# A change to a kernel

A Trainium2 kernel in raw Bass. Each change is traced through the code before it is run; then its result is given, and at the end why.

## The inputs

From the reference program:

~~~python
D_MODEL = 1024
BATCH = 1
SEQ = 256
DEPTH = 1
GRID_W = 64
CTX_LEN = 256
HEAD_DIM = 64
N_Q_HEADS = 8
N_KV_HEADS = 2
Q_PER_KV = N_Q_HEADS // N_KV_HEADS
ATTN_WIDTH = N_Q_HEADS * HEAD_DIM
KV_WIDTH = N_KV_HEADS * HEAD_DIM
WINDOW = 128
BLOCK = 128
ROPE_BASE = 10000.0
ROPE_PAIRS = HEAD_DIM // 4
CONV_WIDTH = D_MODEL // 2
CONV_K = 3
PEER_HEADS = 8
PEER_KEY_DIM = 256
PEER_N_KEYS = 128
PEER_N_EXPERTS = PEER_N_KEYS * PEER_N_KEYS
PEER_TOPK = 16
PEER_CHUNK = 128
N_MOD = 6
EPS = 1e-6
NEG_INF = -1e30
PROJ_SIZES = (ATTN_WIDTH, KV_WIDTH, KV_WIDTH, CONV_WIDTH, CONV_WIDTH, CONV_WIDTH, D_MODEL, D_MODEL)
PROJ_WIDTH = sum(PROJ_SIZES)
PROJ_SPLITS = tuple(int(s) for s in np.cumsum(PROJ_SIZES)[:-1])
KV_START = ATTN_WIDTH
KV_END = ATTN_WIDTH + 2 * KV_WIDTH
CHUNK = 64
N_META = 16
Q_BLOCK = 128
MLA_HEADS = 8
MLA_Q_RANK = 384
MLA_KV_RANK = 256
MLA_NOPE = 128
MLA_ROPE = 64
MLA_V = 128
ROPE_HALF = MLA_ROPE // 2
ROPE_THETA = 10000.0
GLA_HEADS = 4
GLA_DV = D_MODEL
def setup_inputs(seed=0):
    out = dict(first_inputs(seed))
    for name, value in second_inputs(seed + 1).items():
        if name != "x":
            out[name + "_2"] = value
    return out
def setup_inputs(seed=0):
    import zlib
    import numpy as np
    out = dict(_drawn_inputs(seed))
    spreads = {}
    factors = {'attn_sink': 5.771,
     'mla_q_norm_2': 8.0,
     'mla_kv_norm_2': 7.13,
     'qn_nope_2': 8.0,
     'qn_pe_2': 8.0,
     'kn_nope_2': 8.0,
     'kn_pe_2': 8.0,
     'gla_norm_2': 30.064,
     'gla_b_a_2': 3.889,
     'norm_ffn_2': 8.0}
    for name, (base, spread) in spreads.items():
        noise = np.random.default_rng([zlib.crc32(name.encode()), seed]).standard_normal(out[name].shape)
        drawn = base * np.exp(spread * noise) if base else spread * noise
        out[name] = jnp.asarray(drawn.astype(out[name].dtype))
    for name, factor in factors.items():
        out[name] = (out[name] * factor).astype(out[name].dtype)
    return out
~~~

## The kernel

This version passes the check below. Parts that the changes do not touch are left out, as marked.

~~~python
import math
import numpy as np
import concourse.bass as bass
from concourse import mybir
F32 = mybir.dt.float32
F32R = mybir.dt.float32r
U32 = mybir.dt.uint32
ALU = mybir.AluOpType
ACT = mybir.ActivationFunctionType
AX_X = mybir.AxisListType.X
P = 128
D = 1024
KD = D // P
T = 256
NT = T // P
CTX = 256
META = 16
TM = T + META
EPS = 1e-6
NEG = -1.0e30
HEAD = 64
GROUP = 4
WINDOW = 128
HEADS = 8
# ... lines 25 to 27 left out
LEVELS = 7
RING = 4
UNIT = KD * P
# ... lines 31 to 38 stand in the diff
MOD_ACC = 8
B_STAT = (3, 7)
B_SCORE = (4, 5)
B_PT = 6
# ... lines 43 to 63 left out
    at, n = {}, 0
# ... lines 65 to 80 left out
    ga, gv = w_in[:, 2304:3328], w_in[:, 3328:4352]
# ... lines 82 to 84 left out
    part = lambda i: w2[:, c[i]:c[i + 1]]
# ... lines 86 to 108 left out
    at, n = unit_table()
# ... lines 110 to 121 left out
    at, n = {}, 0
    for key, size in table:
        at[key] = (n, size)
# ... lines 125 to 142 left out
        first = i % (2 * half) < half
# ... lines 144 to 150 left out
        "iota": np.tile(np.arange(P), (P, 1)), "token": np.tile(i[:, None], (1, 64)),
# ... lines 152 to 154 left out
    place = np.where((i % HEAD < 32)[:, None], pos[None, :] // 64, pos[None, :] % 64).astype(f32)
# ... lines 156 to 160 left out
    first = {"rot": rotation(16), "cos": np.cos(angle), "sin": np.sin(angle),
             "mask": mask.transpose(1, 0, 2).reshape(P, -1)}
# ... lines 163 to 184 left out
        self.unit, self.ready, self.pairs, self.rows, self.cols = unit, ready, pairs, rows, cols
        self.engine, self.take = engine, take
        self.start, self.stop = True, True
        self.each = ()
def build(nc, stream, xc, metaT, vectors, common, consts1, consts2, keys1, keys2, w_a2, out):
    units, n_units = unit_table()
    top = [(nc.sbuf_base + 31) // 32 * 8]
    def place(name, shape, dtype=F32, at=None):
        size = math.prod(shape[1:])
        where = top[0] if at is None else at
        t = nc.alloc_sbuf_tensor_at(name, shape, dtype, offset=4 * where)
        if at is None:
            top[0] += (size + 7) // 8 * 8
        return t, where
    ring, _ = place("ring", [P, RING, UNIT])
    resid, _ = place("resid", [P, KD, T])
# ... lines 201 to 209 stand in the diff
    con, _ = place("con", [P, n_con])
    mod, _ = place("mod", [P, 48, 2])
    scale1, _ = place("scale1", [P, KD, 2])
    scale2, _ = place("scale2", [P, KD])
    small, _ = place("small", [P, 32])
    half_gate, _ = place("half_gate", [P, KD])
# ... lines 216 to 223 stand in the diff
    def v_(name, i=0, n=1):
        a = vec_at[name][0] + i
        return vec[:, a:a + n]
# ... lines 227 to 229 left out
    ident, blk64, iota, ones = c_("ident"), c_("blk64"), c_("iota"), onesbuf[:, :]
# ... lines 231 to 233 left out
        def take(self, *shape):
            n = math.prod(shape)
            a = self.at
            self.at += n
            assert self.at <= self.n, (self.at, self.n)
            ap = self.t[:, a:a + n]
            if len(shape) == 2:
                ap = ap.rearrange("p (a b) -> p a b", a=shape[0])
            if len(shape) == 3:
                ap = ap.rearrange("p (a b c) -> p a b c", a=shape[0], b=shape[1])
            return ap
    gates_dram = {b: nc.dram_tensor(f"gates{b}", (P, P, P), F32, kind="Internal").ap() for b in (1, 2)}
    ps = nc.alloc_psum_tensor("ps", [P, 8, 512], F32)
    sems = {}
    def S(name):
        if name not in sems:
            sems[name] = nc.alloc_semaphore(name)
        return sems[name]
    def wait(eng, name, value):
        if value > 0:
            eng.wait_ge(S(name), value)
# ... lines 255 to 257 left out
    for unit in range(n_units):
# ... lines 259 to 263 left out
    def arrival(unit):
        return ring_full[place_of[unit]], 16 * nth_there[unit]
    def slot(unit):
        p = place_of[unit]
        return ring[:, p, :] if p < RING else s_area[:, (p - RING) * UNIT:(p - RING + 1) * UNIT]
# ... lines 269 to 286 left out
    G1.at = 3 * 2 * HALF
# ... lines 288 to 290 left out
    A2 = Space(arena, P * T)
# ... lines 292 to 297 left out
    hin, n2, sq2 = named("hin", KD, TM), A2.take(KD, TM), A2.take(KD, TM)
    cq_b, cqn, ckv_b, ckvn = named("cq", 3, T), A2.take(3, T), A2.take(2, TM), A2.take(2, TM)
    kpe_raw, kpe_n, kpe_rot = A2.take(TM), A2.take(TM), A2.take(TM)
    qnope, qnope_n = named("qnope", HEADS, T), named("qnope_n", HEADS, T)
    qpe, qpe_rot = named("qpe", 4, T), A2.take(4, T)
# ... lines 303 to 312 left out
    la, lb = G2.take(GLA_HEADS, TM), G2.take(GLA_HEADS, TM)
    silu_g = G2.take(KD, T)
    SA = Space(s_area, NT * HEADS * 2 * P)
# ... lines 316 to 321 stand in the diff
        out = []
        for shape in sizes:
# ... lines 324 to 345 left out
    acts = arena
    K = Space(gbuf, 10240)
# ... lines 348 to 351 left out
    gate_sum = K.take(2, 4)
    K.at = (K.at + 7) // 8 * 8
    picks_pos, _ = place("picks_pos", [P, 64], U32, at=gbuf_at + K.at)
# ... lines 355 to 370 stand in the diff
    def tile(group, unit, ready, pairs, rows, cols, engine, take):
        t = Tile(unit, ready, pairs, rows, cols, engine, take)
        if engine:
            taken[engine] += 1
        t.n, t.seq, t.bank = len(tiles), taken.get(engine, 0), len(tiles) % NPROJ
        tiles.append(t)
        group_of.setdefault(group, []).append(t.n)
    def std_pairs(unit, rhs, k=KD, at=0):
        return [(slot(unit)[:, at + i * P:at + (i + 1) * P], rhs[:, i]) for i in range(k)]
    def take_copy(dst):
        def f(kind, eng, src):
            return eng.copy(dst, src) if kind == "act" else eng.tensor_copy(dst, src)
        return f
    def take_func(dst, func):
        def f(kind, eng, src):
            return eng.activation(dst, src, func)
        return f
    def take_gate(dst):
        def f(kind, eng, src):
            return eng.activation(dst, src, ACT.Tanh, scale=0.5)
        return f
    def take_times(dst, other, scalar=None):
        def f(kind, eng, src):
            if scalar is None:
                return eng.tensor_tensor(dst, src, other, ALU.mult)
            return eng.scalar_tensor_tensor(dst, src, scalar, other, ALU.mult, ALU.mult)
        return f
    MOD_BANKS = (4, 5, 6, 7)
# ... lines 399 to 439 left out
    def v_pairs(u, src, t, n):
        return [(src[:, k, t:t + n], slot(u)[:, k * P:(k + 1) * P]) for k in range(KD)]
# ... lines 442 to 448 left out
        for _ in range((0, 2, 2, 1)[j]):
# ... lines 450 to 463 left out
        def f(kind, eng, src):
            chain(eng.tensor_tensor(z_b[:, i, :], src, gc_b[:, i, :], ALU.mult), eng)
            w = lambda tap: v_("conv_w", tap * 4 + i)
            chain(eng.tensor_scalar(conv_b[:, i, :], z_b[:, i, :], w(1), None, ALU.mult), eng)
            chain(eng.scalar_tensor_tensor(conv_b[:, i, 1:T], z_b[:, i, 0:T - 1], w(0), conv_b[:, i, 1:T],
                                           ALU.mult, ALU.add), eng)
            return eng.scalar_tensor_tensor(conv_b[:, i, 0:T - 1], z_b[:, i, 1:T], w(2), conv_b[:, i, 0:T - 1],
                                            ALU.mult, ALU.add)
# ... lines 472 to 496 left out
        def f(kind, eng, src):
            if n == 0:
                eng.wait_ge(S("taken_act"), sig1_taken)
            return eng.scalar_tensor_tensor(mixed[:, n, :], sga[:, n, :], 1.0, src, ALU.add, ALU.mult)
        return f
    def add_take(dst, gate, tmp):
        def f(kind, eng, src):
            chain(eng.scalar_tensor_tensor(tmp, gate, 1.0, src, ALU.add, ALU.mult), eng)
            return eng.tensor_tensor(dst, dst, tmp, ALU.add)
# ... lines 506 to 523 left out
        def f(kind, eng, src):
            dst = resid[:, n, :]
            if scalar is None:
                return eng.scalar_tensor_tensor(dst, src, 0.5, dst, ALU.mult, ALU.add)
            return eng.scalar_tensor_tensor(dst, src, scalar(n), dst, ALU.mult, ALU.add)
# ... lines 529 to 533 left out
    def group2(key, dst, ready, rhs, n, engine="act", k=KD, per=1, make=take_copy, width=None):
# ... lines 535 to 550 left out
    for i, u in enumerate(units["uq"]):
        for s in range(2):
            m = 2 * i + s
            dst = qnope[:, m, :] if m < HEADS else qpe[:, m - HEADS, :]
# ... lines 555 to 558 left out
    KT2 = [(0, P), (P, P), (T, META)]
    for half, u in enumerate(units["ukv_v"]):
        for t, (a, n) in enumerate(KT2):
# ... lines 562 to 571 stand in the diff
    gates2_taken = taken["act"]
    def wo_mla_take(n):
        def f(kind, eng, src):
            if n == 0:
                eng.wait_ge(S("taken_act"), gates2_taken)
            return eng.scalar_tensor_tensor(mixed2[:, n, :], sgate_a[:, n, :], 1.0, src, ALU.add, ALU.mult)
# ... lines 578 to 598 left out
    def pe_tiles(pe, numbers):
        for n in numbers:
            t = tiles[n]
            pe.wait_ge(S(arrival(t.unit)[0]), arrival(t.unit)[1])
            if t.ready:
                wait(pe, *t.ready)
            before = tiles[n - NPROJ] if n >= NPROJ else t
            if before.engine and n >= NPROJ:
                wait(pe, "taken_" + before.engine, before.seq)
            last = len(t.pairs) - 1
            for i, (lhs, rhs) in enumerate(t.pairs):
                for name in t.each:
                    wait(pe, name, i + 1)
                mm = pe.matmul(ps[0:t.rows, t.bank, 0:t.cols], lhs, rhs, start=(t.start and i == 0),
                               stop=(t.stop and i == last))
            mm.then_inc(S("tile_done"), 1)
    def take_tiles(kind, eng, numbers):
        for n in numbers:
            t = tiles[n]
            for m in weigh_at.get(n, ()):
                weigh_mod(kind, eng, m)
            if t.engine == kind:
                eng.wait_ge(S("tile_done"), n + 1)
                t.take(kind, eng, ps[0:t.rows, t.bank, 0:t.cols]).then_inc(S("taken_" + kind), 1)
# ... lines 623 to 632 stand in the diff
            self.each = each
            self.src = src
# ... lines 635 to 651 left out
        def act(self, eng):
            for r in self.ready:
                wait(eng, *r)
            for k in range(self.steps):
# ... lines 656 to 658 left out
                if self.each:
                    wait(eng, *self.each(k))
                eng.activation(self.squares[:, a, 0:self.cols], self.src[:, a, :], ACT.Square).then_inc(S("norm_squared"), 1)
            for g in range(len(self.groups)):
                eng.wait_ge(S("norm_inverted"), self.g0 + g + 1)
                r = self.root[:, (self.g0 + g) % 2, 0:self.cols]
# ... lines 665 to 670 stand in the diff
            for g, group in enumerate(self.groups):
                wait(eng, "norm_inverted", self.g0 + g - 1)
                bank = B_STAT[(self.g0 + g) % 2]
                for i, k in enumerate(group):
                    if self.each:
                        eng.wait_ge(S("norm_squared"), self.s0 + k + 1)
                    mm = eng.matmul(ps[:, bank, 0:self.cols], self.lhs, self.squares[:, k, 0:self.cols],
                                    start=(i == 0), stop=(i == len(group) - 1))
# ... lines 679 to 684 stand in the diff
                eng.wait_ge(S("norm_summed"), self.g0 + g + 1)
                chain(eng.tensor_scalar(r, ps[:, B_STAT[(self.g0 + g) % 2], 0:self.cols], 1.0 / self.width, EPS,
                                        ALU.mult, ALU.add), eng)
                eng.reciprocal(r, r).then_inc(S("norm_inverted"), 1)
            for r in self.ready:
                wait(eng, *r)
            n = len(self.groups)
            invert(0)
            for g in range(n):
# ... lines 694 to 700 left out
                for k in self.groups[g]:
                    ins = eng.scalar_tensor_tensor(self.dst(k), self.src[:, k, :], self.gain(k), root, ALU.mult, ALU.mult)
                    if self.done_each:
                        ins.then_inc(S(self.done_each), 1)
# ... lines 705 to 735 left out
    def early_hi(act, b, half, table="wq"):
        unit, h = units[f"{table}{b}"][0] + half // 2, halves(b, table) + half
# ... lines 738 to 742 left out
    def early_lo(dve, b, half, table="wq"):
        unit, h = units[f"{table}{b}"][0] + half // 2, halves(b, table) + half
# ... lines 745 to 748 left out
        def f(act, k):
            if k == KD - 2:
                early_hi(act, b, 0)
                early_hi(act, b, 1)
            if k == KD - 1:
                early_hi(act, b, 2)
# ... lines 755 to 757 left out
        def f(dve, root):
            for k in range(KD + ENTER_LAG):
                if k < KD:
                    dve.scalar_tensor_tensor(h_full[:, k, :], resid[:, k, :], gain(k), root, ALU.mult, ALU.mult)\
                       .then_inc(S("peer_in"), 1)
                j = k - ENTER_LAG
                if j < 0:
                    continue
                dve.wait_ge(S("hsplit_hi"), (b - 1) * KD + j + 1)
                hi, lo = hsplit[:, 0, j, :].bitcast(F32), hsplit[:, 1, j, :]
                if b == 1:
                    ins = dve.scalar_tensor_tensor(lo, h_full[:, j, :], mod[:, 24 + j, 0:1], hi, ALU.add, ALU.subtract)
                else:
                    ins = dve.tensor_tensor(lo, h_full[:, j, :], hi, ALU.subtract)
                ins.then_inc(S("hsplit_ready"), 1)
# ... lines 773 to 883 left out
    norm_ckv = Norm(ckv_b, sq2, 2, TM, [[0, 1]], ones, 256, rs2, [("norm_summed", 5)],
                    lambda k: v_("kv_norm", k), dst=lambda k: ckvn[:, k, :], done="ckv_ready")
    kpe3 = kpe_raw.rearrange("p (a t) -> p a t", a=1)
# ... lines 887 to 895 stand in the diff
                    [("o_gla_ready", 4), ("norm_summed", 27)], lambda k: v_("gla_norm", k % 2),
                    dst=lambda k: og_n[:, k, :], done="og_normed")
    ffn_taken = tiles[group_of["w_out"][-1]].seq
    norm_ffn = Norm(resid[:, :, :], sq2, KD, T, [list(range(KD))], ones, D, rs2, [],
                    None, apply=enter_peer(2, lambda k: v_("norm_ffn", k)), before_square=before_square(2),
                    each=lambda k: ("taken_dve", ffn_taken - KD + k + 1))
    rope_count = [0]
    class Rope:
        def __init__(self, items, n, rot, cos, sin, ready, tmp, done, taken=None):
# ... lines 905 to 957 left out
        def __init__(self, items, n_keys, key_tiles, scale, probs, pt, fill, ready, outs, step=None):
# ... lines 959 to 1085 left out
    for h in range(HEADS):
        outs2.append((region(h), attn2[:, h, :]))
        rows = slice((h % 2) * 64, (h % 2) * 64 + 64)
        for t in range(NT):
            q = slice(t * P, (t + 1) * P)
            items2.append(dict(
# ... lines 1092 to 1095 left out
                copy=h if t == NT - 1 else None, wait_out=h - 1))
    att2 = Attention(items2, TM, KT2, 192 ** -0.5, probs2, pt2,
                     pieces([group_of["gate_a"][4:], group_of["gate_b"]], len(items2)),
                     [("kn_ready", 1), ("rope2_ready", 2), ("taken_act", v2_taken)], outs2,
                     step=dict(pe=lambda eng, i: pe_gla_level(eng, i - 1), dve=lambda eng, i: dve_gla_level(eng, i),
                               act=lambda eng, i: act_gla_level(eng, i + 1)))
# ... lines 1102 to 1107 stand in the diff
                pe.wait_ge(S("gla_logit_taken"), 1)
            pe.matmul(ps[:, 4 + h % 3, 0:TM], wa2_b[0:16, h * P:(h + 1) * P], ga_b[0:16, :], start=True,
                      stop=True).then_inc(S("gla_logit"), 1)
    def dve_gla_decay(dve):
        dve.wait_ge(S("taken_act"), ga_taken)
# ... lines 1113 to 1135 left out
        act.activation(lb, lb, ACT.Exp, scale=-1.0).then_inc(S("gla_e"), 1)
        act.wait_ge(S("gla_e"), 1)
        act.activation(lb, lb, ACT.Ln, bias=1.0).then_inc(S("gla_log"), 1)
# ... lines 1139 to 1168 left out
        dist = t * LEVELS + n
# ... lines 1170 to 1183 left out
        src = ps[:, GLA_BANK, :].rearrange("p (h i) -> p h i", h=GLA_HEADS)
# ... lines 1185 to 1187 left out
        ins = dve.tensor_tensor(atmp, src, mask, ALU.mult)
# ... lines 1189 to 1191 left out
    def act_gla_level(act, m):
# ... lines 1193 to 1195 left out
        if n < LEVELS:
# ... lines 1197 to 1199 left out
            act.activation(gd, gd, ACT.Exp, scale=-1.0).then_inc(S("gla_fade"), 1)
    def pe_gla_level(pe, m):
# ... lines 1202 to 1204 left out
        wait(pe, "gla_kept", m)
# ... lines 1206 to 1208 left out
        mm.then_inc(S("gla_pair"), 1)
    def pe_gla_out(pe):
# ... lines 1211 to 1213 left out
        for h in range(GLA_HEADS):
            pe.transpose(ps[0:META, 3, h * P:(h + 1) * P], kdec[0][:, h, :], ident)
        for h in range(GLA_HEADS):
            mm = pe.transpose(ps[:, 6, h * P:(h + 1) * P], kdec[1][:, h, :], ident)
# ... lines 1218 to 1224 stand in the diff
            src = 2 if n == 0 else 0
            for h in range(GLA_HEADS):
                bank = 3 if h < 2 else 7
                mm = pe.matmul(ps[:, bank, (h % 2) * 256:(h % 2 + 1) * 256], kdecT[n][0:rows, h, :],
                               gv[0:rows, src, h * 256:(h + 1) * 256], start=True, stop=True)
            mm.then_inc(S("gla_state"), 1)
# ... lines 1231 to 1233 left out
        for t in range(NT):
            for h in range(GLA_HEADS):
                for e in range(2):
# ... lines 1237 to 1241 left out
                    if x % 4 == 3:
                        mm.then_inc(S("gla_o"), 1)
# ... lines 1244 to 1257 left out
    def act_gla_out(act):
        act.wait_ge(S("gla_turned"), 1)
        act.copy(kdecT[0][0:META, :, :], ps[0:META, 3, :].rearrange("p (h d) -> p h d", h=GLA_HEADS))
        act.copy(kdecT[1], ps[:, 6, :].rearrange("p (h d) -> p h d", h=GLA_HEADS)).then_inc(S("gla_turned_copied"), 1)
# ... lines 1262 to 1273 left out
        return pe.matmul(ps[:, bank, 0:T], w_lo, m_both[:, 0, :], start=False, stop=stop)
    UB = 4
# ... lines 1276 to 1282 stand in the diff
    TAKE_SLOT = 2 * TURN_UNIT + 4
    NQ = 16
    BEFORE = {"wq": 0, "u": NQ, "v": NQ + P}
    PER_BLOCK = NQ + 2 * P
    def halves(b, table):
        return ((b - 1) * PER_BLOCK + BEFORE[table]) * 2
    def banks_freed(b, table):
        return (b - 1) * (NQ + P + 4) + BEFORE[table]
    def peer_pe_scores(pe, b):
        pe.wait_ge(S("u_bank_free"), banks_freed(b, "u") + 4)
        pe.wait_ge(S(f"keys_loaded{b}"), 16)
        for t in range(NT):
            for j in range(16):
                bank = (4 if t == 0 else 0) + j // 4
                mm = pe.matmul(ps[:, bank, (j % 4) * P:(j % 4 + 1) * P],
                               q_area[:, j * T + t * P:j * T + (t + 1) * P], keys_area[:, j, :], start=True, stop=True)
                if j % 4 == 3:
                    mm.then_inc(S("peer_scored"), 1)
    def peer_act_scores(act, b):
        for m in range(8):
            t, n = m // 4, m % 4
# ... lines 1304 to 1310 stand in the diff
            eng.wait_ge(S("u_bank_free"), i * per + (banks_freed(b, table) + s + 1))
        if kind == "act":
            eng.wait_ge(S(arrival(unit)[0]), i * (16 * per // RING) + arrival(unit)[1])
        for half in range(2):
            hslot = (h0 + half) % HLRING
            raw = slot(unit)[:, half * HALF:(half + 1) * HALF]
            if kind == "pe":
                eng.wait_ge(S("split_hi"), i * 2 * per + (h0 + half + 1))
                eng.wait_ge(S("split_lo"), i * 2 * per + (h0 + half + 1))
                for n in range(KD // 2):
# ... lines 1321 to 1325 left out
                    mm = passes(eng, ps[:, s % 4, 0:T], w, m, k == 0, k == KD - 1)
                mm.then_inc(S("split_used"), 1)
            if kind == "act" and 2 * s + half >= ready:
                eng.wait_ge(S("split_used"), i * 2 * per + (h0 + half + HLRING * b - HLRING + 1))
                eng.copy(hl[:, hslot, 0, :], raw).then_inc(S("split_hi"), 1)
            if kind == "dve" and 2 * s + half >= ready:
                eng.wait_ge(S("split_hi"), i * 2 * per + (h0 + half + 1))
                eng.tensor_tensor(hl[:, hslot, 1, :], raw, hl[:, hslot, 0, :].bitcast(F32), ALU.subtract)\
# ... lines 1334 to 1340 stand in the diff
            for s in range(UB):
                u_unit(kind, eng, b, i, s, table=table)
    def load_gelu(act, b):
        act.activation(small[:, 15 + b:16 + b], v_("sink"), ACT.Gelu)
    def take_unit(eng, b, i, s, per=4, table="u"):
        eng.wait_ge(S("split_used"), i * 2 * per + (halves(b, table) + HLRING * b + 2 * s + 2))
        dst, func = (acts, ACT.Gelu) if table == "u" else (q_area, ACT.Copy)
        eng.activation(dst[:, ds(i * (per * T) + s * T, T)], ps[:, s % 4, 0:T], func).then_inc(S("u_bank_free"), 1)
    def topk_part(eng, i, q, n):
        t, h = i // 2, (i % 2) * ITEMS + q
        scores = s_area[:, t * 2048 + h * 256:t * 2048 + (h + 1) * 256]
        at = slice(q * TOPK, q * TOPK + 8)
        at8 = slice(q * TOPK + 8, (q + 1) * TOPK)
        both = [(x, scores[:, x * P:(x + 1) * P], tmpbuf[:, x * P:(x + 1) * P]) for x in range(2)]
# ... lines 1355 to 1375 left out
        if n == 6:
            eng.max(best[:, at], keybuf[:, :])
        if n == 7:
            eng.max_index(picks_pos[:, at], best[:, at], keybuf[:, :])
# ... lines 1380 to 1386 stand in the diff
    def lookup_part(eng, b, i, n):
        best = picks_best[:, i, :].rearrange("p (m k) -> p m k", k=TOPK)
        g4 = gates[:, i, :].rearrange("p (m k) -> p m k", k=TOPK)
        row = slice(i % 2 * 64, i % 2 * 64 + 64)
# ... lines 1391 to 1395 left out
        if n == 1:
            eng.tensor_scalar(rank1, pos_f, 1.0 / TOPK, -15.0 / 32, ALU.mult, ALU.add)
            eng.drain()
# ... lines 1399 to 1440 left out
        late = gates[:, 2:4, :].rearrange("p a b -> p (a b)")
# ... lines 1442 to 1444 left out
    def pool_scatter(pool, b):
# ... lines 1446 to 1448 left out
        for i in range(2):
            pool.wait_ge(S("picks_ready"), 2 * (b - 1) + i + 1)
            for head in range(ITEMS):
                wait(pool, "scattered", 16 * sent)
# ... lines 1453 to 1461 left out
    PER_ZERO = P * P // ZEROS // ZERO_PARTS
    def zero_part(eng, b, n):
# ... lines 1464 to 1520 stand in the diff
        at = s % GATE_RING
        dve.wait_ge(S(f"gates_in{at}"), i * 16 + 16 * ((b - 1) * N_IT + s // GATE_RING + 1))
        c = ds(i * (UB * T) + s * T, P)
        dve.tensor_tensor(acts[:, c], acts[:, c], gring[:, at, :], ALU.mult).then_inc(S("gate_applied"), 1)
    def v_loop(kind, eng, b):
        v_first = units[f"v{b}"][0]
        def last_banks(pe):
            for half in range(2):
                for s in (UB - 2, UB - 1):
                    h = halves(b, "v") + 2 * s + half
                    pe.wait_ge(S("split_hi"), (N_IT - 1) * 2 * UB + h + 1)
                    pe.wait_ge(S("split_lo"), (N_IT - 1) * 2 * UB + h + 1)
                for n in range(KD // 2):
                    for s in (UB - 2, UB - 1):
                        hslot = (halves(b, "v") + 2 * s + half) % HLRING
                        w = [hl[:, hslot, x, n * P:(n + 1) * P] for x in range(2)]
                        mm = wide_passes(pe, half * KD // 2 + n, w[0], w[1], csplit[:, s % CRING, :, :], False, s == UB - 1)
# ... lines 1538 to 1547 stand in the diff
                c = ds(i * (UB * T) + s * T, T)
                if kind == "act":
                    eng.wait_ge(S(arrival(unit)[0]), i * 16 + arrival(unit)[1])
                for half in range(2):
                    hslot = (h0 + half) % HLRING
                    part = slice(half * HALF, (half + 1) * HALF)
                    if kind == "act":
                        eng.wait_ge(S("split_used"), i * 2 * UB + (h0 + half + HLRING * b - HLRING + 1))
# ... lines 1556 to 1571 stand in the diff
                            w = [hl[:, hslot, x, n * P:(n + 1) * P] for x in range(2)]
                            mm = wide_passes(eng, half * KD // 2 + n, w[0], w[1], csplit[:, cslot, :, :],
                                             first and s == 0, False)
# ... lines 1575 to 1584 stand in the diff
        if kind == "pe":
            last_banks(eng)
    def peer_pe(pe, b):
        u_unit("pe", pe, b, 0, 0, first=True, table="wq")
        pe.wait_ge(S("peer_in"), KD * b)
        pe.drain().then_inc(S("split_used"), HLRING - EARLY)
# ... lines 1591 to 1597 left out
        u_loop("pe", pe, b, 1, TURN_UNIT // UB)
        for s in range(TURN_UNIT // UB * UB, P):
# ... lines 1600 to 1613 stand in the diff
        enter_act(act, b)
        for s in range(UB):
# ... lines 1616 to 1621 left out
        take_unit(act, b, NQ // UB, -1, table="wq")
        early_hi(act, b, 3, "u")
# ... lines 1624 to 1641 stand in the diff
            u_unit("dve", dve, b, 0, s, table="wq", ready=EARLY)
        u_loop("dve", dve, b, 1, NQ // UB, table="wq")
        for half in range(HLRING):
            early_lo(dve, b, half, "u")
        dve.wait_ge(S("peer_s_copied"), 8 * b)
        def between(n):
            i, step = divmod(n, ROUND_SLOTS)
            if i < ROUNDS and step < ITEMS * ITEM_SLOTS:
                topk_part(dve, i, *divmod(step, ITEM_SLOTS))
            elif i < ROUNDS:
# ... lines 1652 to 1666 stand in the diff
            src = ps[:, k, part * T:(part + 1) * T]
            if b == 1:
# ... lines 1669 to 1671 left out
        for k in range(KD + 1):
            half, n = divmod(k, KD // 2)
            if k < KD:
                if n < KD // 2 - 1:
                    dve.wait_ge(S("bank_final"), (b - 1) * (KD - 2) + half * (KD // 2 - 1) + n + 1)
                else:
                    dve.wait_ge(S("split_used"), used - 2 + 2 * half)
# ... lines 1679 to 1925 left out
~~~

## The check

Each version is built for the chip and then run in the instruction-level simulator with its race detector on. The run must end, and the outputs must be finite and agree with the reference within bounds. A version can fail by a data race, a semaphore race, a deadlock, NaN or inf, wrong values, a read of memory that it has not written, or a refusal by the build. The simulator fills memory that was never written with NaN and refuses most reads of bytes that still belong to an earlier tile.

## Change 1, to the kernel above

~~~diff
--- before.py
+++ after.py
@@ -31,8 +31,11 @@
 HALF = UNIT // 2
 HLRING = 4
 CRING = 4
-GRING = 4
-ACT_HOT = 4
+HOT_RING = 3
+PER_GROUP = 4
+N_GROUPS = P // PER_GROUP
+LATE = 12
+FIRST_LATE = P - LATE
 GATE_RING = 4
 ZEROS = 512
 NPROJ = 3
@@ -201,9 +204,12 @@
     s_area, _ = place("s_area", [P, NT * HEADS * 2 * P])
     arena, _ = place("arena", [P, P * T])
     gbuf, gbuf_at = place("gbuf", [P, 10240])
+    keybuf, _ = place("keybuf", [P, 2 * P])
+    tmpbuf, _ = place("tmpbuf", [P, 2 * P])
+    place("late_rest", [P, 4 * P])
     hl, _ = place("hl", [P, HLRING, 2, HALF], F32R, at=gbuf_at)
     hsplit, _ = place("hsplit", [P, 2, KD, T], F32R, at=gbuf_at + 2 * HLRING * HALF)
-    csplit, _ = place("csplit", [P, CRING, 2, T], F32R, at=gbuf_at + 2 * HLRING * HALF + 2 * KD * T)
+    csplit, _ = place("csplit", [P, CRING, 2, T], F32R, at=gbuf_at + 2 * HLRING * HALF)
     vec_at, n_vec = offsets(VECS)
     con_at, n_con = offsets(CONSTS)
     vec, _ = place("vec", [P, n_vec])
@@ -216,8 +222,6 @@
     twice_w, _ = place("twice_w", [P, 2, KD])
     onesbuf, _ = place("onesbuf", [P, P])
     topbuf, _ = place("topbuf", [P, 2, TOPK])
-    keybuf, _ = place("keybuf", [P, 2 * P])
-    tmpbuf, _ = place("tmpbuf", [P, 2 * P])
     gring, _ = place("gring", [P, GATE_RING, P])
     zeros, _ = place("zeros", [P, ZEROS])
     assert top[0] * 4 <= nc.sbuf_usable_end, (top[0] * 4, nc.sbuf_usable_end)
@@ -316,6 +320,7 @@
     sgate_a, sgate_b = SA.take(KD, T), SA.take(KD, T)
     gq, gk = A2.take(GLA_HEADS, T), A2.take(GLA_HEADS, TM)
     gv = A2.take(3, D)
+    gv_rows = A2.take(2, TM)
     assert hin.shape[1] * TM >= 4 * GLA_HEADS * P and P == T // 2
     def over(first, *sizes):
         at = arena_at(first)
@@ -355,16 +360,14 @@
     picks_key, _ = place("picks_key", [P, 2, 64], U32, at=gbuf_at + K.at + 64)
     picks_at, _ = place("picks_at", [P, 2, 64], U32, at=gbuf_at + K.at + 192)
     K.take(320)
+    late, _ = place("late", [P, LATE, P], at=gbuf_at + K.at)
+    assert K.at + LATE * P <= 10240 + 8 * P
     hit = s_area[:, 0:64 * TOPK].rearrange("p (c a) -> p c a", a=TOPK)
     KINDS = 5
-    sel = s_area[:, 1024:1024 + KINDS * P].rearrange("p (c t) -> p c t", c=KINDS)
-    hot1 = gbuf[:, 0:GRING * 8 * P].rearrange("p (r t i) -> p r t i", r=GRING, t=8)
-    hot2 = gbuf[:, GRING * 8 * P:2 * GRING * 8 * P].rearrange("p (r t i) -> p r t i", r=GRING, t=8)
     H = Space(s_area, NT * HEADS * 2 * P)
-    H.take(1664)
-    first_rows = [H.take(P) for _ in range(3)]
-    hot_dist = [H.take(ACT_HOT, P) for _ in range(2)]
-    first_rows += [H.take(P) for _ in range(5)]
+    hot1 = H.take(HOT_RING, PER_GROUP, P)
+    hot2 = H.take(HOT_RING, PER_GROUP, P)
+    sel = H.take(KINDS, P)
     tiles = []
     taken = {"act": 0, "dve": 0}
     group_of = {}
@@ -562,10 +565,16 @@
             pairs = [(ckvn[:, k, a:a + n], slot(u)[:, k * 512:(k + 1) * 512]) for k in range(2)]
             tile("ukv_v", u, None, pairs, n, 512, "act", take_copy(v2[0:n, t, half * 512:(half + 1) * 512]))
     v2_taken = taken["act"]
+    def gv_take(i):
+        def f(kind, eng, src):
+            wait(eng, "gv_turned", i - 1)
+            return eng.copy(gv_rows[:, i % 2, :], src)
+        return f
+    gv_tile, gv_seq = [], []
     for i, u in enumerate(units["gv"]):
-        for t, (a, n) in enumerate(KT2):
-            tile("gv", u, None, v_pairs(u, n2, a, n), n, P, "act", take_copy(gv[0:n, t, i * P:(i + 1) * P]))
-    gv_taken = taken["act"]
+        tile("gv", u, None, std_pairs(u, n2), P, TM, "act", gv_take(i))
+        gv_tile.append(len(tiles) - 1)
+        gv_seq.append(taken["act"])
     group2("gg", silu_g, None, nT, T, make=lambda d: take_func(d, ACT.Silu))
     group2("gate_a", sgate_a, None, nT, T, make=take_gate)
     group2("gate_b", sgate_b, None, nT, T, make=take_gate)
@@ -623,10 +632,40 @@
     def pieces(group, parts):
         n = group_of[group] if isinstance(group, str) else [m for g in group for m in g]
         return [n[len(n) * i // parts:len(n) * (i + 1) // parts] for i in range(parts)]
+    GV_GROUPS = ((0,), (1,), (), (2,), (3,), (), (4,), (5,), (), (6,), (7,), ())
+    GV_HALF = 4
+    def pe_gv_turn(pe, i):
+        pe.wait_ge(S("taken_act"), gv_seq[i])
+        if i == GV_HALF:
+            pe.wait_ge(S("gv_kept"), 1)
+        for t, (a, n) in enumerate(KT2):
+            mm = pe.transpose(ps[0:n, 4 + t, i % GV_HALF * P:(i % GV_HALF + 1) * P], gv_rows[:, i % 2, a:a + n], ident)
+        mm.then_inc(S("gv_turned"), 1)
+    def act_gv_keep(act, half):
+        act.wait_ge(S("gv_turned"), GV_HALF * (half + 1))
+        for t, (a, n) in enumerate(KT2):
+            ins = act.copy(gv[0:n, t, half * 512:(half + 1) * 512], ps[0:n, 4 + t, :])
+        ins.then_inc(S("gv_kept"), 1)
+    def gv_fill(kind, eng, g):
+        for i in GV_GROUPS[g]:
+            if kind == "pe":
+                pe_tiles(eng, gv_tile[i:i + 1])
+                if i:
+                    pe_gv_turn(eng, i - 1)
+            else:
+                take_tiles("act", eng, gv_tile[i:i + 1])
+                if i == GV_HALF:
+                    act_gv_keep(eng, 0)
+        if g == len(GV_GROUPS) - 1:
+            if kind == "pe":
+                pe_gv_turn(eng, len(gv_tile) - 1)
+            else:
+                act_gv_keep(eng, 1)
     norm_count = [0, 0, 0]
     class Norm:
         def __init__(self, src, squares, n, cols, groups, lhs, width, root, ready, gain, dst=None, done=None, apply=None, fill=None,
-                     each=None, done_each=None, before_square=None):
+                     each=None, done_each=None, before_square=None, beside=None):
+            self.beside = beside
             self.before_square = before_square
             self.fill = fill
             self.done_each = done_each
@@ -665,6 +704,8 @@
                 eng.sqrt(r, r).then_inc(S("norm_rooted"), 1)
                 if self.fill:
                     take_tiles("act", eng, self.fill[g])
+                if self.beside:
+                    self.beside("act", eng, g)
         def pe(self, eng):
             if not self.each:
                 eng.wait_ge(S("norm_squared"), self.s0 + 1)
@@ -679,6 +720,8 @@
                 mm.then_inc(S("norm_summed"), 1)
                 if self.fill:
                     pe_tiles(eng, self.fill[g])
+                if self.beside:
+                    self.beside("pe", eng, g)
         def dve(self, eng):
             def invert(g):
                 r = self.root[:, (self.g0 + g) % 2, 0:self.cols]
@@ -887,9 +930,9 @@
     norm_kpe = Norm(kpe3, sq2, 1, TM, [[0]], blk64, 64, rs2, [("norm_summed", 6)],
                     lambda k: v_("kn_pe"), dst=lambda k: kpe_n, done="kpe_ready")
     norm_qn = Norm(qnope, sq2, HEADS, T, flat_groups(HEADS), ones, P, rs2, [("taken_act", uq_taken), ("norm_summed", 7)],
-                   lambda k: v_("qn_nope"), dst=lambda k: qnope_n[:, k, :], done="qn_ready", fill=pieces("gv", 12)[:HEADS])
+                   lambda k: v_("qn_nope"), dst=lambda k: qnope_n[:, k, :], done="qn_ready", beside=gv_fill)
     norm_qpe = Norm(qpe, sq2, 4, T, flat_groups(4), blk64, 64, rs2, [("norm_summed", 15)],
-                    lambda k: v_("qn_pe"), dst=lambda k: qpe[:, k, :], done="qpe_ready", fill=pieces("gv", 12)[HEADS:])
+                    lambda k: v_("qn_pe"), dst=lambda k: qpe[:, k, :], done="qpe_ready", beside=lambda kind, eng, g: gv_fill(kind, eng, HEADS + g))
     norm_kn = Norm(knope, sq2, HEADS, TM, flat_groups(HEADS), ones, P, rs2, [("taken_act", uk_taken), ("norm_summed", 19)],
                    lambda k: v_("kn_nope"), dst=lambda k: knope_n[:, k, :], done="kn_ready", fill=pieces([group_of["gg"][4:], group_of["gate_a"][:4]], HEADS))
     norm_gla = Norm(o_gla, sq2, KD, T, [[2 * h, 2 * h + 1] for h in range(GLA_HEADS)], ones, 256, rs2,
@@ -1102,6 +1145,7 @@
     GLA_BANK = 3
     def pe_gla_decay(pe):
         pe.wait_ge(S("taken_act"), ga_taken)
+        pe.wait_ge(S("gv_kept"), 2)
         pe.wait_ge(S("wa2_loaded"), 16)
         for h in range(GLA_HEADS):
             if h == 3:
@@ -1218,7 +1262,7 @@
         mm.then_inc(S("gla_turned"), 1)
         pe_tiles(pe, group_of["wo_mla"][1:2])
         pe.wait_ge(S("gla_turned_copied"), 1)
-        pe.wait_ge(S("taken_act"), gv_taken)
+        pe.wait_ge(S("gv_kept"), 2)
         pe.wait_ge(S("norm_inverted"), 27)
         for n in range(2):
             rows = META if n == 0 else P
@@ -1276,7 +1320,7 @@
     N_IT = P // UB
     ITEMS = 4
     ROUNDS = NT * HEADS // ITEMS
-    ITEM_SLOTS, LOOK_SLOTS = 10, 18
+    ITEM_SLOTS, LOOK_SLOTS = 9, 18
     ROUND_SLOTS = ITEMS * ITEM_SLOTS + LOOK_SLOTS
     EXP_LAG = 2
     TURN_UNIT = ROUNDS * ROUND_SLOTS // 2 + 1
@@ -1304,7 +1348,7 @@
             act.wait_ge(S("peer_scored"), (b - 1) * 8 + m + 1)
             act.copy(s_area[:, t * 2048 + n * 512:t * 2048 + (n + 1) * 512],
                      ps[:, (4 if t == 0 else 0) + n, :]).then_inc(S("peer_s_copied"), 1)
-    def u_unit(kind, eng, b, i, s, per=4, extra=None, first=False, table="u", ready=0):
+    def u_unit(kind, eng, b, i, s, per=4, extra=None, first=False, table="u", ready=0, take=True):
         unit = units[f"{table}{b}"][0] + s
         h0 = halves(b, table) + 2 * s
         if kind == "pe":
@@ -1334,7 +1378,7 @@
                    .then_inc(S("split_lo"), 1)
             if kind == "dve" and extra:
                 extra(2 * s + half)
-        if kind == "act" and not (first and s < 2):
+        if kind == "act" and take and not (first and s < 2):
             take_unit(eng, b, i, s - 2, per, table)
     def u_loop(kind, eng, b, it0, it1, table="u"):
         with eng.Fori(it0, it1) as i:
@@ -1380,7 +1424,7 @@
             eng.match_replace(tmpbuf[:, :], best[:, at], keybuf[:, :], NEG)
         if n == 8:
             eng.max(best[:, at8], tmpbuf[:, :])
-        if n == 9:
+            eng.drain()
             eng.max_index(picks_pos[:, at8], best[:, at8], tmpbuf[:, :])
         eng.drain()
     ROUND = 1.5 * 2.0 ** 23
@@ -1464,57 +1508,70 @@
         rows = gates_dram[b].rearrange("j i t -> j (i t)")[:, n * PER_ZERO * ZEROS:(n + 1) * PER_ZERO * ZEROS]
         wide = zeros[:, :].rearrange("p (o n) -> p o n", o=1).broadcast_to([P, PER_ZERO, ZEROS])
         eng.dma_start(rows.rearrange("j (o n) -> j o n", o=PER_ZERO), wide).then_inc(S(f"zeroed{b}"), 16)
-    NG = P // 8
-    HOT_AHEAD = 2
+    FIRST_STEP = FIRST_LATE - 1
+    STEPS = LATE
+    def groups_of(step):
+        return [g for g in range(N_GROUPS) if g * STEPS // N_GROUPS == step]
+    def on_act(g):
+        return 1 + g % 2
     def base(b):
-        return (b - 1) * (NG + GRING)
-    def dve_hots(dve, b, g, slot_):
-        if g < 2:
-            dve.wait_ge(S("split_used"), halves(b, "u") + HLRING * b + 2 * P - 3 + g)
-        else:
-            dve.wait_ge(S("e_ready"), base(b) + g + 1)
-        c = slice(g * 8, g * 8 + 8)
-        dve.tensor_tensor(hot1[:, slot_, :, :], sel[:, 0, c].rearrange("p (t o) -> p t o", o=1).broadcast_to([P, 8, P]),
-                          iota.rearrange("p (o i) -> p o i", o=1).broadcast_to([P, 8, P]), ALU.is_equal)
-        if g == 1:
-            dve.wait_ge(S("e_ready"), base(b) + g + 1)
-        for t in range(ACT_HOT, 8):
-            ins = dve.tensor_scalar(hot2_row(g, t), iota, sel[:, 1, g * 8 + t:g * 8 + t + 1],
-                                    sel[:, 2, g * 8 + t:g * 8 + t + 1], ALU.is_equal, ALU.mult)
+        return (b - 1) * N_GROUPS
+    def hot_slot_free(eng, b, g):
+        if g >= HOT_RING:
+            eng.wait_ge(S("e_ready"), base(b) + g - HOT_RING + 1)
+    def dve_hots(dve, b, g):
+        hot_slot_free(dve, b, g)
+        at = g * PER_GROUP
+        c = slice(at, at + PER_GROUP)
+        dve.tensor_tensor(hot1[:, g % HOT_RING, :, :],
+                          sel[:, 0, c].rearrange("p (t o) -> p t o", o=1).broadcast_to([P, PER_GROUP, P]),
+                          iota.rearrange("p (o i) -> p o i", o=1).broadcast_to([P, PER_GROUP, P]), ALU.is_equal)
+        for t in range(on_act(g), PER_GROUP):
+            ins = dve.tensor_scalar(hot2[:, g % HOT_RING, t, :], iota, sel[:, 1, at + t:at + t + 1],
+                                    sel[:, 2, at + t:at + t + 1], ALU.is_equal, ALU.mult)
         ins.then_inc(S("hots_dve"), 1)
-    def hot2_row(g, t):
-        return first_rows[t] if g == 0 else hot2[:, g % GRING, t, :]
-    def act_hots(act, b, g, slot_):
+    def act_hots(act, b, g):
         if g == 0:
             act.wait_ge(S("sel_taken"), b)
-        dist = hot_dist[slot_ % 2]
-        one = lambda c, t: sel[:, c, g * 8 + t:g * 8 + t + 1]
-        for t in range(ACT_HOT):
-            ins = act.activation(dist[:, t, :], iota, ACT.Abs, bias=one(3, t))
+        hot_slot_free(act, b, g)
+        one = lambda c, t: sel[:, c, g * PER_GROUP + t:g * PER_GROUP + t + 1]
+        row = lambda t: hot2[:, g % HOT_RING, t, :]
+        for t in range(on_act(g)):
+            ins = act.activation(row(t), iota, ACT.Abs, bias=one(3, t))
         ins.then_inc(S("hot_dist_ready"), 1)
-        act.wait_ge(S("hot_dist_ready"), g + ((b - 1) * NG + 1))
-        if g > 0:
-            act.wait_ge(S("e_ready"), base(b) + g + 1)
-        for t in range(ACT_HOT):
-            ins = act.activation(hot2_row(g, t), dist[:, t, :], ACT.Relu, bias=one(2, t), scale=one(4, t))
+        act.wait_ge(S("hot_dist_ready"), base(b) + g + 1)
+        for t in range(on_act(g)):
+            ins = act.activation(row(t), row(t), ACT.Relu, bias=one(2, t), scale=one(4, t))
         ins.then_inc(S("hots_act"), 1)
-    def e_banks(slot_):
-        return ps[:, 2 * slot_:2 * slot_ + 2, :].rearrange("p s n -> p (s n)")
-    def pe_gates(pe, b, g, slot_):
-        pe.wait_ge(S("hots_dve"), g + ((b - 1) * NG + 1))
-        pe.wait_ge(S("hots_act"), g + ((b - 1) * NG + 1))
-        pe.wait_ge(S("gated"), g + (base(b) + 1))
-        for t in range(8):
-            mm = pe.matmul(e_banks(slot_)[:, t * P:(t + 1) * P], hot1[:, slot_, t, :], hot2_row(g, t),
+    def e_bank(g):
+        return ps[:, 4 + g % 4, :].rearrange("p (t i) -> p i t", t=PER_GROUP)
+    def pe_gates(pe, b, g):
+        pe.wait_ge(S("hots_dve"), base(b) + g + 1)
+        pe.wait_ge(S("hots_act"), base(b) + g + 1)
+        if g >= 4:
+            pe.wait_ge(S("late_kept"), base(b) + g - 3)
+        for t in range(PER_GROUP):
+            mm = pe.matmul(ps[:, 4 + g % 4, t * P:(t + 1) * P], hot1[:, g % HOT_RING, t, :], hot2[:, g % HOT_RING, t, :],
                            start=True, stop=True)
         mm.then_inc(S("e_ready"), 1)
-    def dve_multiply(dve, b, g, slot_):
+    def acts_of(g):
+        return acts[:, :].rearrange("p (i t) -> p i t", t=T)[:, :, P + g * PER_GROUP:P + (g + 1) * PER_GROUP]
+    def dve_multiply(dve, b, g):
         if g == 0:
-            dve.wait_ge(S("u_bank_free"), banks_freed(b + 1, "wq"))
-        dve.wait_ge(S("e_ready"), g + (base(b) + GRING + 1))
-        a8 = acts[:, :].rearrange("p (i t) -> p i t", t=T)[:, :, ds(g * 8 + P, 8)]
-        src = e_banks(slot_).rearrange("p (t i) -> p i t", t=8)
-        dve.tensor_tensor(a8, a8, src, ALU.mult).then_inc(S("gated"), 1)
+            dve.wait_ge(S("u_bank_free"), banks_freed(b, "u") + FIRST_LATE + 4)
+        dve.wait_ge(S("e_ready"), base(b) + g + 1)
+        a4 = acts_of(g)[:, 0:FIRST_LATE, :]
+        dve.tensor_tensor(a4, a4, e_bank(g)[:, 0:FIRST_LATE, :], ALU.mult).then_inc(S("gated"), 1)
+    def act_keep_late(act, b, g):
+        act.wait_ge(S("gated"), base(b) + g + 1)
+        if g == 0 and b > 1:
+            act.wait_ge(S("late_used"), b - 1)
+        act.copy(late[:, :, g * PER_GROUP:(g + 1) * PER_GROUP], e_bank(g)[:, FIRST_LATE:P, :]).then_inc(S("late_kept"), 1)
+    def dve_multiply_late(dve, b):
+        dve.wait_ge(S("late_kept"), base(b + 1))
+        dve.wait_ge(S("u_bank_free"), banks_freed(b + 1, "wq"))
+        a = acts[:, FIRST_LATE * T:].rearrange("p (i t) -> p i t", t=T)[:, :, P:T]
+        dve.tensor_tensor(a, a, late[:, :, :], ALU.mult).then_inc(S("late_used"), 1)
     def ds(a, n):
         return bass.ds(a, n) if not isinstance(a, int) else slice(a, a + n)
     def multiply(dve, b, i, s):
@@ -1538,10 +1595,24 @@
                     if n < KD // 2 - 1:
                         mm.then_inc(S("bank_final"), 1)
                 mm.then_inc(S("split_used"), 2)
+        def first_weights():
+            for half in range(2):
+                h = halves(b, "v") + half
+                part = slice(half * HALF, (half + 1) * HALF)
+                if kind == "act":
+                    if half == 0:
+                        eng.wait_ge(S(arrival(v_first)[0]), arrival(v_first)[1])
+                    eng.wait_ge(S("split_used"), h + HLRING * b - HLRING + 1)
+                    eng.copy(hl[:, h % HLRING, 0, :], slot(v_first)[:, part]).then_inc(S("split_hi"), 1)
+                if kind == "dve":
+                    eng.wait_ge(S("split_hi"), h + 1)
+                    eng.tensor_tensor(hl[:, h % HLRING, 1, :], slot(v_first)[:, part], hl[:, h % HLRING, 0, :].bitcast(F32),
+                                      ALU.subtract).then_inc(S("split_lo"), 1)
         def body(i, first, last):
             for s in range(UB):
                 if kind == "pe" and last and s >= UB - 2:
                     continue
+                split_ahead = first and s == 0
                 unit = v_first + s
                 cslot = s % CRING
                 h0 = halves(b, "v") + 2 * s
@@ -1556,16 +1627,22 @@
                         if half == 0:
                             eng.wait_ge(S("gate_applied"), i * UB + ((b - 1) * P + s + 1))
                             eng.copy(csplit[:, cslot, 0, :], acts[:, c]).then_inc(S("csplit_hi"), 1)
-                        eng.copy(hl[:, hslot, 0, :], slot(unit)[:, part]).then_inc(S("split_hi"), 1)
+                        if not split_ahead:
+                            eng.copy(hl[:, hslot, 0, :], slot(unit)[:, part]).then_inc(S("split_hi"), 1)
                     if kind == "dve":
                         if half == 0:
                             eng.wait_ge(S("csplit_hi"), i * UB + ((b - 1) * P + s + 1))
-                            eng.tensor_tensor(csplit[:, cslot, 1, :], acts[:, c], csplit[:, cslot, 0, :].bitcast(F32),
-                                              ALU.subtract)
-                        eng.wait_ge(S("split_hi"), i * 2 * UB + (h0 + half + 1))
-                        eng.tensor_tensor(hl[:, hslot, 1, :], slot(unit)[:, part], hl[:, hslot, 0, :].bitcast(F32),
-                                          ALU.subtract).then_inc(S("split_lo"), 1)
+                            ins = eng.tensor_tensor(csplit[:, cslot, 1, :], acts[:, c],
+                                                    csplit[:, cslot, 0, :].bitcast(F32), ALU.subtract)
+                            if split_ahead:
+                                ins.then_inc(S("csplit_first"), 1)
+                        if not split_ahead:
+                            eng.wait_ge(S("split_hi"), i * 2 * UB + (h0 + half + 1))
+                            eng.tensor_tensor(hl[:, hslot, 1, :], slot(unit)[:, part], hl[:, hslot, 0, :].bitcast(F32),
+                                              ALU.subtract).then_inc(S("split_lo"), 1)
                     if kind == "pe":
+                        if split_ahead and half == 0:
+                            eng.wait_ge(S("csplit_first"), b)
                         eng.wait_ge(S("split_hi"), i * 2 * UB + (h0 + half + 1))
                         eng.wait_ge(S("split_lo"), i * 2 * UB + (h0 + half + 1))
                         for n in range(KD // 2):
@@ -1575,10 +1652,19 @@
                         mm.then_inc(S("split_used"), 1)
                 if kind == "dve" and not (last and s >= UB - 2):
                     multiply(eng, b, i, s + 2)
+        first_weights()
+        if kind == "act":
+            take_unit(eng, b, N_IT, -1)
+            for g in groups_of(STEPS - 1):
+                act_keep_late(eng, b, g)
         if kind == "dve":
+            for g in groups_of(STEPS - 1):
+                dve_multiply(eng, b, g)
             for s in range(2):
                 multiply(eng, b, 0, s)
         body(0, True, False)
+        if kind == "dve":
+            dve_multiply_late(eng, b)
         with eng.Fori(1, N_IT - 1) as i:
             body(i, False, False)
         body(N_IT - 1, False, True)
@@ -1600,14 +1686,11 @@
             u_unit("pe", pe, b, 0, s)
             if s == TURN_UNIT:
                 pe_turn(pe, b)
-        pe.drain().then_inc(S("e_ready"), GRING)
-        pe.drain().then_inc(S("gated"), GRING)
-        pe.wait_ge(S("u_bank_free"), banks_freed(b, "u") + P + 2)
-        pe_gates(pe, b, 0, 0)
+            if s >= FIRST_STEP:
+                for g in groups_of(s - FIRST_STEP):
+                    pe_gates(pe, b, g)
         pe.wait_ge(S("u_bank_free"), banks_freed(b + 1, "wq"))
-        for g in range(1, NG):
-            pe_gates(pe, b, g, g % GRING)
-        pe.wait_ge(S("gated"), b * (NG + GRING))
+        pe.wait_ge(S("late_kept"), base(b + 1))
         v_loop("pe", pe, b)
     def peer_act(act, b):
         act.drain().then_inc(S("u_bank_free"), 4)
@@ -1624,18 +1707,29 @@
         peer_act_scores(act, b)
         load_gelu(act, b)
         exp_at = {(i * ROUND_SLOTS + ITEMS * ITEM_SLOTS) // 2 + EXP_LAG: i for i in range(ROUNDS)}
-        for s in range(P):
+        for s in range(FIRST_STEP):
             u_unit("act", act, b, 0, s, first=True, ready=HLRING)
             if s in exp_at:
                 i = exp_at[s]
                 act.wait_ge(S("gates_shifted"), ROUNDS * (b - 1) + i + 1)
                 act.activation(gates[:, i, :], gates[:, i, :], ACT.Exp).then_inc(S("gates_exp"), 1)
-        act_hots(act, b, 0, 0)
-        take_unit(act, b, N_IT, -2)
-        take_unit(act, b, N_IT, -1)
-        for g in range(1, NG):
-            act_hots(act, b, g, g % GRING)
-        act.wait_ge(S("gated"), b * (NG + GRING))
+        first = groups_of(0)
+        act_hots(act, b, first[0])
+        u_unit("act", act, b, 0, FIRST_STEP)
+        for g in first[1:]:
+            act_hots(act, b, g)
+        take_unit(act, b, 0, FIRST_STEP - 1)
+        for step in range(STEPS):
+            s = FIRST_STEP + step
+            u_unit("act", act, b, 0, s + 1, take=False)
+            if step:
+                now = groups_of(step)
+                act_hots(act, b, now[0])
+                for g in groups_of(step - 1):
+                    act_keep_late(act, b, g)
+                for g in now[1:]:
+                    act_hots(act, b, g)
+            take_unit(act, b, 0, s)
         v_loop("act", act, b)
     def peer_dve(dve, b):
         for s in range(UB):
@@ -1652,15 +1746,20 @@
                 lookup_part(dve, b, i, step - ITEMS * ITEM_SLOTS)
             if n == TAKE_SLOT:
                 take_turned(dve, b)
-        for s in range(P):
+        for s in range(FIRST_STEP):
             u_unit("dve", dve, b, 0, s, extra=between, ready=HLRING)
-        for g in range(HOT_AHEAD):
-            dve_hots(dve, b, g, g)
-        for g in range(NG):
-            if g + HOT_AHEAD < NG:
-                dve_hots(dve, b, g + HOT_AHEAD, (g + HOT_AHEAD) % GRING)
-            dve_multiply(dve, b, g, g % GRING)
-        dve.wait_ge(S("gated"), b * (NG + GRING))
+        first = groups_of(0)
+        for g in first[:-1]:
+            dve_hots(dve, b, g)
+        u_unit("dve", dve, b, 0, FIRST_STEP)
+        dve_hots(dve, b, first[-1])
+        for step in range(STEPS):
+            if step:
+                for g in groups_of(step - 1):
+                    dve_multiply(dve, b, g)
+                for g in groups_of(step):
+                    dve_hots(dve, b, g)
+            u_unit("dve", dve, b, 0, FIRST_STEP + step + 1)
         v_loop("dve", dve, b)
         used = halves(b + 1, "wq") + HLRING * b
         def add_half(k, part):
~~~

### Trace

1. The diff in order.
- Constants: GRING and ACT_HOT go; HOT_RING 3, PER_GROUP 4, N_GROUPS 32, LATE 12 and FIRST_LATE 116 come.
- Placement: keybuf and tmpbuf move behind gbuf, late_rest is added, csplit moves to gbuf word 4096.
- gv_rows joins A2; `late` sits after K; hot1 and hot2 move into s_area, and sel moves within it.
- gv tiles become 8 transposed tiles, turned through banks 4 to 6 with gv_turned and gv_kept.
- Norm gets `beside`; ITEM_SLOTS goes from 10 to 9; u_unit gets `take`.
- Hots and gates are rewritten: e_ready, gated, late_kept, late_used.
- v_loop gets first_weights and csplit_first; the peer_pe, peer_act and peer_dve schedules are interleaved.

2. Layout. hl is 4·2·512 = 4096 words, hsplit is words 4096 to 8191, and csplit (2048 words) now lies at 4096 to 6143 over hsplit. Does a csplit write meet PE reads of hsplit? ACT issues `take_unit(eng, b, N_IT, -1)` before body. Its split_used wait with i=32, s=-1 is 256 + halves + 4b, the last half of unit 127. The ACT csplit copy follows it, and the DVE low part waits csplit_hi. Closed.

3. `late` has 1536 words, and the assert keeps it within 10240+1024, exactly keybuf 256 + tmpbuf 256 + late_rest 512. keybuf and tmpbuf are used in topk_part. Slots per block are 4·(36+18) = 216, ended by unit 107, while late is written after `gated`, from unit 116 on. TAKE_SLOT = 2·109+4 = 222, below 2·115 = 230, so every `between` action still runs. Total space grows by 2 KiB; sizes of vec and con are left out, so the total cannot be formed.

4. s_area: hot1 is 0..1535, hot2 1536..3071, sel 3072..3711, of 4096. sel overlaps round 3 scores (3072 up), which DVE finished before slot 222. ACT writes hot2 only after `sel_taken`. hit (0..1023) belongs to DVE, like hot1. Closed.

5. gv values. The tile is `std_pairs(u, n2)`: unit columns as lhs, n2 as rhs, giving output channels × 272 tokens. Each turn puts [128, n] into ps[0:n, 4+t, ·], tokens as rows. Four units fill 512 columns, and keep copies them to the matching half of gv. The values match the old direct tile.

6. gv order. Tile i goes to gv_rows slot i%2 after `gv_turned >= i-1`, which covers turn i-2. PE issues turn i-1 after tile i. At i=4, ACT takes tile 4 and then waits gv_turned 4; turn 3 comes right after PE's tile 4, so it arrives. Turn 4, issued at i=5, waits gv_kept 1. Group 11 does turn 7 and keep 1 (gv_turned 8). No cycle. pe_gla_out waits gv_kept 2 before reading gv.

7. Could other users of banks 4 to 6 overlap? The norm uses 3 and 7, tiles 0 to 2, and gla decay waits gv_kept 2. Rope's banks and the main order are left out, so no collision can be shown.

8. Groups by step, g·12//32: step 0 has 0,1,2; step 1 has 3,4,5; step 2 has 6,7; step 3 has 8,9,10; step 10 has 27,28,29; step 11 has 30,31; step 12 is empty, so PE at s=127 issues none.

9. First trip. ACT: hots 0, split 115 with take 113, hots 1,2, take 114, split 116, take 115. DVE: hots 0,1, unit 115, hots 2, unit 116. PE: unit 115, gates 0,1,2, unit 116, gate 3. DVE multiply 0 waits banks_freed+120, meaning units 0..115 taken, which take 115 meets. It covers exactly columns 0..115, so concurrent ACT Gelu writes at unit 116 and up are disjoint.

10. Step 1: ACT runs split 117, hots 3, keep 0,1,2, hots 4,5, take 116. PE gate 4 needs late_kept 1, gate 5 needs 2. Keeps need gated 1..3, which DVE gives before hots 3,4,5. hots 5 needs e_ready 3, already met from step 0. DVE then does unit 117, which PE needs only after gate 5. No cycle.

11. Middle, step 3: gates 8,9,10 need late_kept 5,6,7. keep 4 was in step 2; keep 6,7 come after hots 8 and before hots 9,10. hots 10 waits e_ready 8, gate 7 of step 2. The order moves forward.

12. Last: step 11 has hots 30, keep 27,28,29, hots 31, take 126. Gate 31 needs late_kept 28, i.e. keep 27. Then ACT runs first_weights, whose split_used waits reach unit 126's halves, take 127, keep 30,31. DVE runs low splits, then multiply 30,31. PE unit 127 needs its low split, issued at the end of DVE's step 11. Closed.

13. PSUM: gate g rewrites bank 4+g%4 after keep g-4, and that keep waited on gated, so both readers are finished. DVE and ACT never read one bank together, which the Trainium skill's PSUM page calls a collision, because the keep waits for the multiply. v_loop on PE waits late_kept 32b and u_bank_free 148b (4+16+128 per block), so all eight banks are free.

14. Removed drains added GRING to e_ready and gated. base(b) is now 32(b-1), and each semaphore gains 32 per block; no count is off. hot_dist_ready and hots_act also gain 32. In-place Abs then Relu is parted by the hot_dist_ready wait.

15. first_weights: split_hi and split_lo each gain two early, and body 0 at s=0 skips them, so totals hold. Slot h%4 is free by the split_used wait. PE formerly learned of csplit's low part from split_lo; for s=0 `csplit_first >= b` replaces it, incremented on that very instruction. At s=1 split_lo again follows the csplit write.

16. dve_multiply_late touches units 116..127, tokens 128..255, after late_kept 32b and all takes. The first ACT read of unit 116 is in iteration 29, behind gate_applied increments issued later on DVE, whose queue the skill calls strict FIFO. For block 2, keep 0 waits late_used 1. Closed.

17. topk: slot 8 has max, drain, max_index, so the read follows the drain. exp_at gives units 20, 47, 74, 101, all under 115, with the same lag to the lookups.

18. No fault follows from the printed lines. The riskiest access is csplit over hsplit, closed by the split_used wait inside `take_unit(eng, b, N_IT, -1)`. What remains is unseen: the A2 and SBUF totals and Rope's bank. The forecast is a pass.

Verdict before the run: it passes the check (chance of passing: 77 in 100).

### Result

The version passed the check.

## Why change 1 passed

A near version failed with a data race:

~~~text
PsumBankConflict: PSUM bank conflict (core 0): Activation READ(ps) and the earlier DVE READ(ps) both use PSUM bank 4, partitions 0-31, and nothing orders them: the earlier instruction is DVE instruction #903 and engine Activation is only synchronized with DVE instructions through #896.
Prior Instruction I-7133 : DVE TensorTensor wait:S[e_ready]>=1 out=[dt.float32@arena_52_set+128:[[32768, 128], [256, 116], [1, 4]]] in=[dt.float32@arena_52_set+128:[[32768, 128], [256, 116], [1, 4]], dt.float32@ps_set+2048:[[4096, 128], [1, 116], [128, 4]]] op=AluOpType.mult  update:S[gated]++1
[cut]
~~~

From that version to this one:

~~~diff
--- before.py
+++ after.py
@@ -210,5 +210,5 @@
     hl, _ = place("hl", [P, HLRING, 2, HALF], F32R, at=gbuf_at)
     hsplit, _ = place("hsplit", [P, 2, KD, T], F32R, at=gbuf_at + 2 * HLRING * HALF)
-    csplit, _ = place("csplit", [P, CRING, 2, T], F32R, at=gbuf_at + 2 * HLRING * HALF + 2 * KD * T)
+    csplit, _ = place("csplit", [P, CRING, 2, T], F32R, at=gbuf_at + 2 * HLRING * HALF)
     vec_at, n_vec = offsets(VECS)
     con_at, n_con = offsets(CONSTS)
@@ -1550,5 +1550,4 @@
         pe.wait_ge(S("hots_act"), base(b) + g + 1)
         if g >= 4:
-            pe.wait_ge(S("gated"), base(b) + g - 3)
             pe.wait_ge(S("late_kept"), base(b) + g - 3)
         for t in range(PER_GROUP):
@@ -1565,5 +1564,5 @@
         dve.tensor_tensor(a4, a4, e_bank(g)[:, 0:FIRST_LATE, :], ALU.mult).then_inc(S("gated"), 1)
     def act_keep_late(act, b, g):
-        act.wait_ge(S("e_ready"), base(b) + g + 1)
+        act.wait_ge(S("gated"), base(b) + g + 1)
         if g == 0 and b > 1:
             act.wait_ge(S("late_used"), b - 1)
@@ -1657,4 +1656,6 @@
         if kind == "act":
             take_unit(eng, b, N_IT, -1)
+            for g in groups_of(STEPS - 1):
+                act_keep_late(eng, b, g)
         if kind == "dve":
             for g in groups_of(STEPS - 1):
@@ -1690,5 +1691,4 @@
                     pe_gates(pe, b, g)
         pe.wait_ge(S("u_bank_free"), banks_freed(b + 1, "wq"))
-        pe.wait_ge(S("gated"), base(b + 1))
         pe.wait_ge(S("late_kept"), base(b + 1))
         v_loop("pe", pe, b)
@@ -1731,6 +1731,4 @@
                     act_hots(act, b, g)
             take_unit(act, b, 0, s)
-        for g in groups_of(STEPS - 1):
-            act_keep_late(act, b, g)
         v_loop("act", act, b)
     def peer_dve(dve, b):
~~~

Each `e_bank(g)` has two readers: DVE multiplies units 0 to 115, and ACT copies units 116 to 127 into `late`. `pe_gates` rotates over banks 4 to 7. The columns differ but the bank and partitions are shared, so ordering by address is not enough. `act_keep_late` holds the order with `act.wait_ge(S("gated"), base(b) + g + 1)`, and `gated` is incremented by that same multiply.

The near version waited for `e_ready` there, the semaphore that also releases the multiply. Both readers could start after one matmul group. Its message names this pair's first case: the DVE multiply waits `e_ready` >= 1, reads `ps_set+2048` (4 × 512, bank 4) over 116 units and increments `gated`. The other side is an Activation read of bank 4, likely the keep of group 0.

The rule comes from the message and from the skill's PSUM page, which counts a ScalarE read against a VectorE read on one bank and quadrant as a collision.

The order is also transitive: `late_kept` g-3 now implies `gated` g-3, so PE can drop its own `gated` waits. Keeps 30 and 31 moved behind `first_weights` on ACT. Placed before it, ACT would wait for multiplies that DVE issues only after low splits needing ACT's `split_hi`, a cycle (not run).

On a chip. No chip run of this version is shown, and a pass in the simulator leaves that open.

The trace in hindsight. The forecast was right. Step 13 decided it: it names the ACT and DVE reads of one bank as a collision and closes them by the keep's wait on `gated`. Steps 8 to 12 recount correctly, among them groups 0, 1, 2 in step 0, 30 and 31 in step 11, gate 31 needing `late_kept` 28, and the multiply's threshold of 120. Step 18 ranks `csplit` over `hsplit` as riskiest, whereas the near version broke at the bank shared by two readers. Steps 3 and 7 left the space total and the Rope banks open because lines are left out; the pass settles both for the build and the simulator only.

To carry over. When a change splits the evacuation of one PSUM bank and quadrant between ACT and DVE, check that one reader waits for the other's completion and not merely for the matmul's, even if both only read different columns. Then check that this added wait closes no cycle with later work on the two queues.
